# A change to a kernel

A Trainium2 kernel in Tile. Each change is traced through the code before it is run; then its result is given, and at the end why.

## The inputs

From the reference program:

~~~python
D_MODEL = 1024
BATCH = 1
SEQ = 512
DEPTH = 2
N_MIXERS = 2
N_CONV = (DEPTH + 1) // 2
N_ATTN = DEPTH // 2
CONV_WIDTH = 31
N_HEADS = 8
HEAD_DIM = D_MODEL // (2 * N_HEADS)
V_DIM = 2 * HEAD_DIM
Q_BLOCK = 128
NUM_BUCKETS = 32
MAX_EXACT = NUM_BUCKETS // 2
MAX_DISTANCE = 128
D_FF = int(math.ceil(8 * D_MODEL / 3 / 256) * 256)
PLE_DIM = 256
EPS = 1e-6
kernel_name = "hybrid_conformer_diffattn_trunk"
_drawn_inputs = setup_inputs
def setup_inputs(seed: int = 0) -> dict:
    key = jax.random.key(seed)
    ks = iter(jax.random.split(key, 64))
    f32 = jnp.float32
    def nrm(shape, scale):
        return jax.random.normal(next(ks), shape, f32) * scale
    def gain(shape):
        return 1.0 + nrm(shape, 0.05)
    D = D_MODEL
    return {
        "x": nrm((BATCH, SEQ, D), 1.0),
        "p": nrm((DEPTH, BATCH, SEQ, PLE_DIM), 1.0),
        "conv_norm_g": gain((N_CONV, D)),
        "conv_w_pw1": nrm((N_CONV, D, 2 * D), D ** -0.5),
        "conv_b_pw1": nrm((N_CONV, 2 * D), 0.02),
        "conv_dw_w": nrm((N_CONV, CONV_WIDTH, D), CONV_WIDTH ** -0.5),
        "conv_dw_b": nrm((N_CONV, D), 0.02),
        "conv_ln_g": gain((N_CONV, D)),
        "conv_ln_b": nrm((N_CONV, D), 0.02),
        "conv_w_pw2": nrm((N_CONV, D, D), D ** -0.5),
        "conv_b_pw2": nrm((N_CONV, D), 0.02),
        "attn_norm_g": gain((N_ATTN, D)),
        "attn_w_qkv": nrm((N_ATTN, D, 3 * D), D ** -0.5),
        "attn_q_norm_g": gain((N_ATTN, HEAD_DIM)),
        "attn_k_norm_g": gain((N_ATTN, HEAD_DIM)),
        "attn_lambda_q1": nrm((N_ATTN, HEAD_DIM), 0.1),
        "attn_lambda_k1": nrm((N_ATTN, HEAD_DIM), 0.1),
        "attn_lambda_q2": nrm((N_ATTN, HEAD_DIM), 0.1),
        "attn_lambda_k2": nrm((N_ATTN, HEAD_DIM), 0.1),
        "attn_sub_norm_g": gain((N_ATTN, V_DIM)),
        "attn_w_o": nrm((N_ATTN, D, D), D ** -0.5),
        "rel_bias": nrm((NUM_BUCKETS, N_HEADS), 0.5),
        "ffn_norm_g": gain((DEPTH, D)),
        "ffn_w_gate": nrm((DEPTH, D, D_FF), D ** -0.5),
        "ffn_w_up": nrm((DEPTH, D, D_FF), D ** -0.5),
        "ffn_w_down": nrm((DEPTH, D_FF, D), D_FF ** -0.5),
        "ple_norm_g": gain((DEPTH, D)),
        "ple_w_gate": nrm((DEPTH, D, D), D ** -0.5),
        "ple_w_proj": nrm((DEPTH, PLE_DIM, D), PLE_DIM ** -0.5),
    }
def setup_inputs(seed=0):
    import zlib
    import numpy as np
    out = dict(_drawn_inputs(seed))
    spreads = {}
    factors = {'conv_b_pw1': 3.077,
     'conv_ln_b': 3.371,
     'attn_q_norm_g': 3.123,
     'attn_k_norm_g': 3.233,
     'attn_lambda_k1': 2.939,
     'attn_lambda_k2': 4.573,
     'attn_sub_norm_g': 2.749,
     'ple_norm_g': 5.69}
    for name, (base, spread) in spreads.items():
        noise = np.random.default_rng([zlib.crc32(name.encode()), seed]).standard_normal(out[name].shape)
        drawn = base * np.exp(spread * noise) if base else spread * noise
        out[name] = __import__('jax').numpy.asarray(drawn.astype(out[name].dtype))
    for name, factor in factors.items():
        out[name] = (out[name] * factor).astype(out[name].dtype)
    return out
~~~

## The kernel

This version passes the check below.

~~~python
import math
from functools import partial
from contextlib import ExitStack
import numpy as np
import concourse.bass as bass
import concourse.tile as tile
from concourse import mybir
from concourse._compat import with_exitstack
from concourse.masks import make_identity
F32 = mybir.dt.float32
F32R = mybir.dt.float32r
AF = mybir.ActivationFunctionType
ALU = mybir.AluOpType
AX = mybir.AxisListType
PSUM = bass.MemoryType.PSUM
DRAM = bass.MemoryType.DRAM
P = 128
S = 512
D = 1024
NC = D // P
NH = 8
DH = 64
KW = 31
DFF = 2816
FC = DFF // P
PARTS = [(0, 8), (8, 8), (16, 6)]
EPS = 1e-6
LAMBDA_INIT = 0.8 - 0.6 * math.exp(-0.3 * 1)
NEG = -1.0e30
RW = 640
VEC = {}
_at = 0
for _n, _c in (
    ("conv_g", 8), ("b_pw1", 16), ("dw_b", 8), ("ln_g", 8), ("ln_b", 8), ("b_pw2", 8),
    ("attn_g", 8), ("ffn_g0", 8), ("ffn_g1", 8), ("ple_g0", 8), ("ple_g1", 8),
    ("sub_g", 1), ("q_g", 1), ("k_g", 1), ("dw_w", 8 * KW),
):
    VEC[_n] = (_at, _c)
    _at += _c
NV = _at
N_PW1, N_PROJ, N_PW2, N_PLE, N_V, N_QK, N_WO = 16, 2, 8, 8, 8, 16, 8
N_FFN = sum(2 * n + NC for _, n in PARTS)
SHIFT = 2
PE_TAPS = (0, 5, 5, 6, 6, 7, 10, 18)
POOL_TAPS = (12, 11, 11, 11, 11, 11, 10, 5)
@with_exitstack
def trunk(ctx, tc, xT, pT, wts, vec, rel, onehot, lamv, out):
    nc = tc.nc
    V, A, G, T = nc.vector, nc.scalar, nc.gpsimd, nc.tensor
    pool = ctx.enter_context(tc.tile_pool(name="sb", bufs=1))
    psum = ctx.enter_context(tc.tile_pool(name="ps", bufs=1, space=PSUM))
    dram = ctx.enter_context(tc.tile_pool(name="dr", bufs=1, space=DRAM))
    uid = [0]
    def sb(shape, tag, bufs, dt=F32):
        uid[0] += 1
        return pool.tile(shape, dt, tag=tag, name=f"{tag}_{uid[0]}", bufs=bufs)
    def ps(tag, bufs, shape=(P, S)):
        uid[0] += 1
        return psum.tile(list(shape), F32, tag=tag, name=f"{tag}_{uid[0]}", bufs=bufs)
    mm = lambda: ps("mm", 4)
    sc = lambda: ps("sc", 2)
    tp = lambda: ps("tp", 2)
    wk = lambda dt=F32, shape=(P, S): sb(list(shape), "wk", 4, dt)
    big = lambda dt=F32, shape=(P, S): sb(list(shape), "big", 5, dt)
    f = lambda ap: ap.bitcast(F32)
    vt = sb([P, NV], "vec", 1)
    NVA = VEC["dw_w"][0]
    nc.scalar.dma_start(vt[:, :NVA], vec[:, :NVA])
    def col(name, i=0):
        a, _ = VEC[name]
        return vt[:, a + i : a + i + 1]
    ident = sb([P, P], "ident", 1)
    make_identity(nc, ident)
    ones = sb([P, P], "ones", 1)
    V.memset(ones, 1.0)
    mhalf = sb([P, 8], "mhalf", 1)
    V.memset(mhalf, -0.5)
    wnext = [0]
    def weight(n=1024, pieces=1, between=()):
        i = wnext[0]
        wnext[0] += 1
        raw = sb([P, 1024], "wraw", 2)
        hi = sb([P, 1024], "whi", 4, F32R)
        lo = sb([P, 1024], "wlo", 4, F32R)
        for k in range(pieces):
            cut = slice(k * n // pieces, (k + 1) * n // pieces)
            nc.sync.dma_start(raw[:, cut], wts[i, :, cut])
            if k < len(between):
                between[k]()
            A.copy(hi[:, cut], raw[:, cut])
            V.tensor_tensor(lo[:, cut], raw[:, cut], f(hi[:, cut]), ALU.subtract)
        return hi, lo
    def mm3(acc, a, b, first, last):
        (ah, al), (bh, bl) = a, b
        T.matmul(acc, al, bh, start=first, stop=False)
        T.matmul(acc, ah, bl, start=False, stop=False)
        return T.matmul(acc, ah, bh, start=False, stop=last)
    def wpart(w, k):
        return tuple(t[:, k * P : (k + 1) * P] for t in w)
    def both(t):
        return t[0], t[1]
    h = [sb([P, S], f"h{c}", 1) for c in range(NC)]
    def split_scaled(src, scale, hi, lo):
        A.activation(hi, src, AF.Copy, scale=scale)
        V.scalar_tensor_tensor(lo, src, scale, f(hi), ALU.mult, ALU.subtract)
    class Norm:
        def __init__(self, g, acc_engine=None):
            self.g, self.u, self.acc = g, [], sb([P, S], "acc", 1)
            self.eng = acc_engine or G
        def chunk(self, c):
            hi = sb([P, S], f"A{2 * c}", 1, F32R)
            lo = sb([P, S], f"A{2 * c + 1}", 1, F32R)
            split_scaled(h[c], col(self.g, c), hi, lo)
            self.u.append((hi, lo))
            if c == 0:
                A.activation(self.acc, h[c], AF.Square)
            else:
                sq = wk()
                A.activation(sq, h[c], AF.Square)
                self.eng.tensor_tensor(self.acc, self.acc, sq, ALU.add)
        def columns(self):
            t = tp()
            for b in range(4):
                T.matmul(t[:, b : b + 1], self.acc[:, b * P : (b + 1) * P], ones[:, 0:1], start=True, stop=True)
            return rsqrt_cols(t[:, 0:4], 4, 1.0 / D)
        def rows(self):
            r = sb([P, S], "rb", 1)
            A.copy(r, to_rows(self.columns()))
            return r
    def rsqrt_cols(src, n, inv):
        v = sb([P, 8], "v8", 2)
        V.tensor_scalar(v[:, :n], src, inv, EPS, ALU.mult, ALU.add)
        r = sb([P, 8], "r8", 2)
        G.tensor_tensor(r[:, :n], v[:, :n], mhalf[:, :n], ALU.pow)
        return r[:, :n]
    def to_rows(r):
        dg = wk()
        V.tensor_tensor(
            dg.rearrange("p (b t) -> p b t", b=4),
            ident.unsqueeze(1).to_broadcast([P, 4, P]),
            r.unsqueeze(2).to_broadcast([P, 4, P]),
            ALU.mult,
        )
        t = tp()
        T.matmul(t, ones, dg, start=True, stop=True)
        return t
    norm = Norm("conv_g")
    def load(c):
        return lambda: nc.sync.dma_start(h[c], xT[c])
    w0 = weight(pieces=2, between=(load(0),))
    norm.chunk(0)
    w1 = weight(pieces=2, between=(load(1), load(2)))
    pairs = [(w1, w0)]
    for c in range(3, NC):
        load(c)()
    nc.sync.dma_start(vt[:, NVA:], vec[:, NVA:])
    for c in range(1, NC):
        norm.chunk(c)
    NPE = max(PE_TAPS)
    dwh = sb([P, NC, NPE], "dwh", 1, F32R)
    dwl = sb([P, NC, NPE], "dwl", 1, F32R)
    dww = vt[:, VEC["dw_w"][0] : VEC["dw_w"][0] + NC * KW].rearrange("p (c j) -> p c j", c=NC)[:, :, 0:NPE]
    A.copy(dwh, dww)
    V.tensor_tensor(dwl, dww, f(dwh), ALU.subtract)
    def pfeatures(layer):
        raw = sb([P, 1024], "wraw", 2)
        nc.sync.dma_start(raw, pT[layer])
        hi, lo = sb([P, 1024], "C1", 2, F32R), sb([P, 1024], "C2", 2, F32R)
        A.copy(hi, raw)
        V.tensor_tensor(lo, raw, f(hi), ALU.subtract)
        return hi, lo
    def project(ph, m, w, o, step=lambda: None):
        acc = mm()
        for k in range(2):
            mm3(
                acc,
                wpart(w, 2 * (m % 4) + k),
                tuple(t[:, k * S : (k + 1) * S] for t in ph),
                k == 0,
                k == 1,
            )
            step()
        A.copy(o, acc)
        return o
    y = []
    PAD = KW - 1
    ups = {}
    accs = {}
    dgs = [0]
    parts = {}
    last_tap = [None]
    rb = None
    def half(w):
        acc = mm()
        for k in range(NC):
            mm3(acc, wpart(w, k), norm.u[k], k == 0, k == NC - 1)
        return acc
    def wt(c, j):
        return col("dw_w", c * KW + j)
    def pe_taps(c):
        acc = accs[c] = sc()
        if not PE_TAPS[c]:
            return
        uh, ul = parts[c]
        for j in range(PE_TAPS[c]):
            if j % 2 == 0:
                dg = sb([P, 4, P], f"D{dgs[0] % 8}", 1, F32R)
                dgs[0] += 1
            dh, dl = dg[:, j % 2 * 2], dg[:, j % 2 * 2 + 1]
            A.activation(dh, ident, AF.Copy, scale=f(dwh[:, c, j : j + 1]))
            A.activation(dl, ident, AF.Copy, scale=f(dwl[:, c, j : j + 1]))
            last_tap[0] = mm3(
                acc, (dh, dl), (uh[:, j : j + S], ul[:, j : j + S]),
                j == 0, j == PE_TAPS[c] - 1 and c < SHIFT,
            )
        if c >= SHIFT:
            T.matmul(acc, one1, shift[0], start=False, stop=False)
            last_tap[0] = T.matmul(acc, one1, shift[1], start=False, stop=True)
    def other_taps(c):
        up, acc = ups[c], accs[c]
        tap = lambda j: up[:, j : j + S]
        a, b = PE_TAPS[c], PE_TAPS[c] + POOL_TAPS[c]
        pacc = wk()
        for j in range(a, b):
            if j == a:
                A.activation(pacc, tap(j), AF.Identity, scale=wt(c, j), bias=col("dw_b", c))
            else:
                pr = sb([P, S], f"C{2 + j % 2}", 2)
                A.activation(pr, tap(j), AF.Copy, scale=wt(c, j))
                G.tensor_tensor(pacc, pacc, pr, ALU.add)
        if not a:
            V.tensor_scalar(acc, tap(b), wt(c, b), None, ALU.mult)
            b += 1
        for j in range(b, KW):
            V.scalar_tensor_tensor(acc, tap(j), wt(c, j), acc, ALU.mult, ALU.add)
        yc = sb([P, S], f"B{c}", 1)
        V.tensor_tensor(yc, acc, pacc, ALU.add)
        y.append(yc)
    one1 = sb([1, P], "one1", 1, F32R)
    A.copy(one1, ones[0:1, :])
    shift = sb([1, S], "bias", 2, F32R), sb([1, S], "bias", 2, F32R)
    sums = {}
    def moments(c):
        if c == 0:
            t = sums["first"] = tp()
            T.matmul(t, ones, y[0], start=True, stop=True)
            A.activation(shift[0], t[0:1, :], AF.Copy, scale=-1.0 / P)
            V.scalar_tensor_tensor(shift[1], t[0:1, :], -1.0 / P, f(shift[0]), ALU.mult, ALU.subtract)
        if c < SHIFT:
            V.scalar_tensor_tensor(y[c], sums["first"], -1.0 / P, y[c], ALU.mult, ALU.add)
        if c < SHIFT - 1:
            return
        for i in range(SHIFT) if c == SHIFT - 1 else (c,):
            if i == 0:
                sums["sq"] = tp()
            if i == 1:
                sums["mean"] = tp()
            sq = wk()
            A.activation(sq, y[i], AF.Square)
            if i > 0:
                T.matmul(sums["mean"], ones, y[i], start=(i == 1), stop=(i == NC - 1))
            T.matmul(sums["sq"], ones, sq, start=(i == 0), stop=(i == NC - 1))
    for c in range(NC):
        wa, wg = pairs[c]
        if c == 0:
            pg, pa = half(wg), half(wa)
            rb = norm.rows()
        if c + 1 < NC:
            pairs.append((weight(), weight())[::-1])
        if c > 0:
            pg = half(wg)
            pe_taps(c - 1)
            pa = half(wa)
        tg, ta = big(), big()
        V.tensor_tensor(tg, pg, rb, ALU.mult)
        A.activation(tg, tg, AF.Sigmoid, bias=col("b_pw1", 8 + c))
        V.tensor_tensor(ta, pa, rb, ALU.mult)
        up = ups[c] = sb([P, S + PAD], f"C{c % 2}", 2)
        G.memset(up[:, :PAD], 0.0)
        V.scalar_tensor_tensor(up[:, PAD:], ta, col("b_pw1", c), tg, ALU.add, ALU.mult)
        if PE_TAPS[c]:
            parts[c] = sb([P, S + PAD], "wth", 2, F32R), sb([P, S + PAD], "wtl", 2, F32R)
            A.copy(parts[c][0], up)
            V.tensor_tensor(parts[c][1], up, f(parts[c][0]), ALU.subtract)
        if c > 0:
            other_taps(c - 1)
        if c > 1:
            with tc.issue_after(last_tap[0].ins):
                moments(c - 2)
    pe_taps(NC - 1)
    with tc.issue_after(last_tap[0].ins):
        moments(NC - 2)
    other_taps(NC - 1)
    moments(NC - 1)
    vs = sb([P, 8], "v8", 2)
    junk = wk()
    for at, t in ((4, sums["mean"]), (0, sums["sq"])):
        for b in range(4):
            last_sum = V.tensor_tensor_reduce(
                out=junk[:, b * P : (b + 1) * P], in0=t[:, b * P : (b + 1) * P], in1=ident,
                scale=1.0 / D, scalar=0.0, op0=ALU.mult, op1=ALU.add, accum_out=vs[:, at + b : at + b + 1],
            )
    V.tensor_tensor(vs[:, 4:8], vs[:, 4:8], vs[:, 4:8], ALU.mult)
    V.tensor_tensor(vs[:, 0:4], vs[:, 0:4], vs[:, 4:8], ALU.subtract)
    lrow = to_rows(rsqrt_cols(vs[:, 0:4], 4, 1.0))
    with tc.issue_after(last_sum.ins):
        for c in range(NC):
            V.scalar_tensor_tensor(y[c], sums["mean"], -1.0 / D, y[c], ALU.mult, ALU.add)
    pp = []
    ph = pfeatures(0)
    for m in range(NC):
        if m % 4 == 0:
            w = weight()
        with tc.issue_after(last_tap[0].ins):
            pp.append(project(ph, m, w, sb([P, S], f"D{m}", 1)))
    z = []
    for c in range(NC):
        V.tensor_tensor(y[c], y[c], lrow, ALU.mult)
        A.activation(y[c], y[c], AF.Silu, scale=col("ln_g", c), bias=col("ln_b", c))
        hi = sb([P, S], f"A{2 * c}", 1, F32R)
        lo = sb([P, S], f"A{2 * c + 1}", 1, F32R)
        A.copy(hi, y[c])
        V.tensor_tensor(lo, y[c], f(hi), ALU.subtract)
        z.append((hi, lo))
    def linear(n_in, src, consume, group0=1, before=None, after=None):
        m = 0
        while m < NC:
            g = group0 if m == 0 else 1
            ws = [weight(n_in * P) for _ in range(g)]
            accs = [mm() for _ in range(g)]
            for k in range(n_in):
                if before:
                    before(k)
                for w_, a_ in zip(ws, accs):
                    mm3(a_, wpart(w_, k), src[k], k == 0, k == n_in - 1)
                    if after:
                        after()
            for i in range(g):
                consume(m + i, accs[i])
            m += g
    norm = Norm("ffn_g0")
    def add_conv(m, acc):
        V.scalar_tensor_tensor(h[m], acc, col("b_pw2", m), h[m], ALU.add, ALU.add)
        norm.chunk(m)
    linear(NC, z, add_conv, 3)
    def ffn(norm, after):
        rb = None
        for at, (f0, n) in enumerate(PARTS):
            hid = []
            for i in range(n):
                wg, wu = weight(), weight()
                pg, pu = mm(), mm()
                for k in range(NC):
                    mm3(pg, wpart(wg, k), norm.u[k], k == 0, k == NC - 1)
                for k in range(NC):
                    mm3(pu, wpart(wu, k), norm.u[k], k == 0, k == NC - 1)
                if rb is None:
                    rb = norm.rows()
                tg, tu = big(), big()
                V.tensor_tensor(tg, pg, rb, ALU.mult)
                A.activation(tg, tg, AF.Silu)
                V.tensor_tensor(tu, pu, rb, ALU.mult)
                V.tensor_tensor(tu, tu, tg, ALU.mult)
                hl = sb([P, 2, S], f"B{i}", 1, F32R)
                A.copy(hl[:, 0], tu)
                V.tensor_tensor(hl[:, 1], tu, f(hl[:, 0]), ALU.subtract)
                hid.append((hl[:, 0], hl[:, 1]))
            def add(m, acc):
                V.tensor_tensor(h[m], acc, h[m], ALU.add)
                if at == len(PARTS) - 1:
                    after.chunk(m)
            linear(n, hid, add, 2)
    def ple(norm, pp, after):
        rb = []
        def gate(m, acc):
            if not rb:
                rb.append(norm.rows())
            t = big()
            V.tensor_tensor(t, acc, rb[0], ALU.mult)
            A.activation(t, t, AF.Sigmoid)
            V.tensor_tensor(t, t, pp[m], ALU.mult)
            V.tensor_tensor(h[m], h[m], t, ALU.add)
            after(m)
        linear(NC, norm.u, gate)
    n2 = Norm("ple_g0")
    ffn(norm, n2)
    norm = Norm("attn_g")
    ple(n2, pp, norm.chunk)
    rl = sb([33, NH], "rl", 1)
    V.memset(rl, 1.0)
    nc.scalar.dma_start(rl[0:32, :], rel)
    oh = sb([33, RW], "C0", 2)
    nc.scalar.dma_start(oh, onehot)
    brow = sb([NH, RW], "C1", 2)
    for k in range(2):
        t = tp()
        T.matmul(t[0:NH, 0 : RW // 2], rl, oh[:, k * (RW // 2) : (k + 1) * (RW // 2)], start=True, stop=True)
        V.tensor_copy(brow[:, k * (RW // 2) : (k + 1) * (RW // 2)], t[0:NH, 0 : RW // 2])
    scr = dram.tile([NH, RW], F32, tag="scr", name="scr")
    nc.scalar.dma_start(scr, brow)
    def bias(hd):
        b = sb([P, S], "bias", 2)
        nc.scalar.dma_start(b, bass.AP(scr.tensor, scr.offset + hd * RW, [[1, P], [1, S]]))
        return b
    lv = wk(F32, (P, 4, DH))
    nc.scalar.dma_start(lv, bass.AP(lamv.tensor, lamv.offset, [[0, P], [DH, 4], [1, DH]]))
    V.tensor_tensor(lv[:, 0:2], lv[:, 0:2], lv[:, 2:4], ALU.mult)
    lam = sb([P, 4], "lam", 1)
    V.tensor_reduce(out=lam[:, 0:2], in_=lv[:, 0:2], op=ALU.add, axis=AX.X)
    A.activation(lam[:, 0:2], lam[:, 0:2], AF.Exp)
    V.tensor_tensor(lam[:, 2:3], lam[:, 1:2], lam[:, 0:1], ALU.subtract)
    V.tensor_scalar(lam[:, 3:4], lam[:, 2:3], -LAMBDA_INIT, None, ALU.add)
    mlam = lam[:, 3:4]
    gains = sb([P, 2], "gains", 1)
    V.tensor_scalar(gains[:, 0:1], col("q_g"), float(DH) ** -0.5, None, ALU.mult)
    V.tensor_scalar(gains[:, 1:2], col("sub_g"), 1.0 - LAMBDA_INIT, None, ALU.mult)
    u = norm.u
    rcol = [None]
    def slab():
        ws = [weight() for _ in range(4)]
        return [
            tuple(t[:, j * S : (j + 1) * S] for t in ws[k])
            for k in range(4)
            for j in range(2)
        ]
    def tokens(ws, tb, between=()):
        acc = mm()
        for k in range(NC):
            a = tuple(t[:, tb * P : (tb + 1) * P] for t in u[k])
            mm3(acc, a, ws[k], k == 0, k == NC - 1)
            if k < len(between) and between[k]:
                between[k]()
        if rcol[0] is None:
            r = sb([P, 4], "rcol", 1)
            V.tensor_copy(r, norm.columns())
            rcol[0] = r
        return acc, rcol[0][:, tb : tb + 1]
    val = {}
    for s in range(2):
        ws = slab()
        for tb in range(4):
            acc, r = tokens(ws, tb)
            vt_ = sb([P, 4, 2, P], f"B{4 * s + tb}", 1, F32R)
            a3 = acc.rearrange("p (h d) -> p h d", h=4)
            A.activation(vt_[:, :, 0, :], a3, AF.Copy, scale=r)
            V.scalar_tensor_tensor(vt_[:, :, 1, :], a3, r, f(vt_[:, :, 0, :]), ALU.mult, ALU.subtract)
            for i in range(4):
                val[4 * s + i, tb] = vt_[:, i].rearrange("p a d -> p (a d)")
    qk = {}
    def unit(pair, ws, tb, between):
        if tb == 0:
            qk[pair] = [sb([P, 2, S], f"C{i}", 2, F32R) for i in range(4)]
        acc, r = tokens(ws, tb, between)
        q = big()
        A.activation(q, acc, AF.Copy, scale=r)
        sq = wk()
        G.tensor_tensor(sq, q, q, ALU.mult)
        ss = sb([P, 8], "v8", 2)
        V.tensor_reduce(out=ss, in_=sq.rearrange("p (g d) -> p g d", g=8), op=ALU.add, axis=AX.X)
        rs = rsqrt_cols(ss, 8, 1.0 / DH)
        q3 = q.rearrange("p (g d) -> p g d", g=8)
        G.tensor_tensor(q3, q3, rs.unsqueeze(2).to_broadcast([P, 8, DH]), ALU.mult)
        return pair, tb, q
    def unit_end(pair, tb, q):
        qh, ql, kh, kl = qk[pair]
        t = tp()
        for i in range(4):
            T.transpose(t[:, i * P : (i + 1) * P], q[:, i * P : (i + 1) * P], ident)
        t4 = t.rearrange("p (h c t) -> p h c t", h=2, c=2)
        for c, g, hi, lo in ((0, gains[:, 0:1], qh, ql), (1, col("k_g"), kh, kl)):
            cut = slice(tb * P, (tb + 1) * P)
            A.activation(hi[:, :, cut], t4[:, :, c], AF.Copy, scale=g)
            V.scalar_tensor_tensor(lo[:, :, cut], t4[:, :, c], g, f(hi[:, :, cut]), ALU.mult, ALU.subtract)
    biases = {}
    state = {}
    def stage_s(hd, qb):
        if qb == 0:
            biases[hd] = bias(hd)
        b = biases[hd]
        n = (qb + 1) * P
        brev = bass.AP(b.tensor, b.offset + (S - 1) - (S - n), [list(b.ap[0]), [-1, n]])
        qh, ql, kh, kl = qk[hd // 2]
        i = hd % 2
        es, st = [], sb([P, 8], "st", 4)
        for c in range(2):
            rows = slice(c * DH, (c + 1) * DH)
            cut = slice(qb * P, (qb + 1) * P)
            acc = sc()
            mm3(
                acc[:, :n],
                (qh[rows, i, cut], ql[rows, i, cut]),
                (kh[rows, i, 0:n], kl[rows, i, 0:n]),
                True, True,
            )
            e = big()
            V.tensor_tensor_reduce(
                out=e[:, :n], in0=acc[:, :n], in1=brev, scale=-1.0, scalar=3.0e38,
                op0=ALU.add, op1=ALU.min, accum_out=st[:, c : c + 1],
            )
            A.activation(e[:, :n], e[:, :n], AF.Exp, scale=-1.0, bias=st[:, c : c + 1], accum_out=st[:, 2 + c : 3 + c])
            es.append(e)
        V.reciprocal(st[:, 4:6], st[:, 2:4])
        V.tensor_tensor(st[:, 6:7], st[:, 5:6], mlam, ALU.mult)
        V.tensor_scalar(es[1][:, :n], es[1][:, :n], st[:, 6:7], None, ALU.mult)
        V.scalar_tensor_tensor(es[0][:, :n], es[0][:, :n], st[:, 4:5], es[1][:, :n], ALU.mult, ALU.add)
        state[hd, qb] = es[0]
    def stage_t(hd, qb):
        w_ = state[hd, qb]
        n = (qb + 1) * P
        t = tp()
        for k in range(qb + 1):
            T.transpose(t[:, k * P : (k + 1) * P], w_[:, k * P : (k + 1) * P], ident)
        hi, lo = sb([P, S], "wth", 2, F32R), sb([P, S], "wtl", 2, F32R)
        A.copy(hi[:, :n], t[:, :n])
        V.tensor_tensor(lo[:, :n], t[:, :n], f(hi[:, :n]), ALU.subtract)
        state[hd, qb] = hi, lo
    oacc = {}
    osb = {}
    def stage_a(hd, qb):
        if qb % 2 == 0:
            oacc[hd, qb // 2] = mm()
        o = oacc[hd, qb // 2][:, (qb % 2) * 2 * P : (qb % 2 + 1) * 2 * P]
        hi, lo = state[hd, qb]
        for k in range(qb + 1):
            cut = slice(k * P, (k + 1) * P)
            T.matmul(o, hi[:, cut], val[hd, k], start=(k == 0), stop=False)
            T.matmul(o[:, 0:P], lo[:, cut], val[hd, k][:, 0:P], start=False, stop=(k == qb))
        if qb % 2 == 1:
            if qb == 1:
                osb[hd] = sb([P, S], f"D{hd}", 1)
            half = osb[hd][:, (qb // 2) * 2 * P : (qb // 2 + 1) * 2 * P].rearrange("p (a d) -> p a d", a=2)
            t4 = oacc[hd, qb // 2].rearrange("p (a c d) -> p a c d", a=2, c=2)
            A.copy(half, t4[:, :, 1])
            V.tensor_tensor(half, t4[:, :, 0], half, ALU.add)
        if qb == 3:
            o_ = osb[hd]
            sq = wk()
            A.activation(sq, o_, AF.Square)
            ss = sb([P, 8], "v8", 2)
            V.tensor_reduce(out=ss[:, 0:4], in_=sq.rearrange("p (g d) -> p g d", g=4), op=ALU.add, axis=AX.X)
            rs = rsqrt_cols(ss[:, 0:4], 4, 1.0 / P)
            o3 = o_.rearrange("p (g d) -> p g d", g=4)
            G.tensor_tensor(o3, o3, rs.unsqueeze(2).to_broadcast([P, 4, P]), ALU.mult)
    ot = {}
    def stage_o(hd):
        t = tp()
        for i in range(4):
            T.transpose(t[:, i * P : (i + 1) * P], osb[hd][:, i * P : (i + 1) * P], ident)
        hi = sb([P, S], f"A{2 * hd}", 1, F32R)
        lo = sb([P, S], f"A{2 * hd + 1}", 1, F32R)
        split_scaled(t, gains[:, 1:2], hi, lo)
        ot[hd] = (hi, lo)
    todo = [(hd, qb) for hd in range(NH) for qb in range(4)]
    stages = []
    for n in range(len(todo) + 3):
        for stage, at in ((stage_s, n), (stage_t, n - 2), (stage_a, n - 3)):
            if 0 <= at < len(todo):
                stages.append((n, partial(stage, *todo[at])))
    def take(n):
        got, stages[:n] = [s for _, s in stages[:n]], []
        return got
    waiting = None
    for pair in range(4):
        ws = slab()
        for tb in range(4):
            between = take(6) if 4 * pair + tb > 4 else [None] * 6
            if waiting:
                between.append(partial(unit_end, *waiting))
            waiting = unit(pair, ws, tb, between)
    unit_end(*waiting)
    done = [0]
    def step():
        if stages:
            n, s = stages.pop(0)
            s()
        else:
            n = 99
        while done[0] < NH and (n - 6) // 4 > done[0]:
            stage_o(done[0])
            done[0] += 1
    ph = pfeatures(1)
    pp = []
    for m in range(NC):
        if m % 4 == 0:
            w = weight()
        step()
        if m < 4:
            o = sb([P, S], f"D{m}", 1)
        elif m % 2 == 0:
            o2 = sb([P, 2, S], "C0" if m == 4 else "C3", 2)
            o = o2[:, 0]
        else:
            o = o2[:, 1]
        pp.append(project(ph, m, w, o, step))
    def heads_until(k):
        while done[0] <= k:
            step()
    norm = Norm("ffn_g1")
    def add_attn(m, acc):
        V.tensor_tensor(h[m], acc, h[m], ALU.add)
        norm.chunk(m)
    linear(NC, ot, add_attn, 2, heads_until, step)
    n2 = Norm("ple_g1")
    ffn(norm, n2)
    def store(m):
        nc.sync.dma_start(out[m], h[m])
    ple(n2, pp, store)
def _stationary(w):
    k, n = w.shape
    return w.reshape(k // P, P, n // P, P).transpose(2, 1, 0, 3).reshape(n // P, P, k)
def _moving(w):
    return w.reshape(4, 2, P, S).transpose(0, 2, 1, 3).reshape(4, P, 2 * S)
def _onehot():
    i = np.arange(RW)
    n = i - (P - 1)
    m = np.maximum(n, 1).astype(np.float32)
    large = 16 + (np.log(m / np.float32(16)) / np.float32(math.log(8)) * np.float32(16)).astype(np.int32)
    b = np.where(n < 16, np.maximum(n, 0), np.minimum(large, 31))
    oh = np.zeros((33, RW), np.float32)
    keep = n >= 0
    oh[b[keep], i[keep]] = 1.0
    oh[32, ~keep] = NEG
    return oh
def _layout(a):
    def pad(t):
        return np.concatenate([t, np.zeros(t.shape[:2] + (1024 - t.shape[2],), t.dtype)], 2) if t.shape[2] < 1024 else t
    tiles = []
    pw1 = _stationary(a["conv_w_pw1"][0])
    for c in range(NC):
        tiles += [pw1[8 + c], pw1[c]]
    def proj(i):
        t = _stationary(a["ple_w_proj"][i])
        return [t[4 * j : 4 * j + 4].transpose(1, 0, 2).reshape(P, 1024) for j in range(2)]
    def ffn(i):
        g, u = _stationary(a["ffn_w_gate"][i]), _stationary(a["ffn_w_up"][i])
        r = []
        for f0, n in PARTS:
            for c in range(f0, f0 + n):
                r += [g[c], u[c]]
            r += list(pad(_stationary(a["ffn_w_down"][i][f0 * P : (f0 + n) * P])))
        return r
    tiles += proj(0)
    tiles += list(_stationary(a["conv_w_pw2"][0]))
    tiles += ffn(0)
    tiles += list(_stationary(a["ple_w_gate"][0]))
    qkv = a["attn_w_qkv"][0]
    for s in range(2):
        tiles += list(_moving(qkv[:, 2 * D + s * S : 2 * D + (s + 1) * S]))
    for pr in range(4):
        cols = []
        for hd in (2 * pr, 2 * pr + 1):
            cols += [qkv[:, hd * P : (hd + 1) * P], qkv[:, D + hd * P : D + (hd + 1) * P]]
        tiles += list(_moving(np.concatenate(cols, 1)))
    tiles += proj(1)
    tiles += list(_stationary(a["attn_w_o"][0]))
    tiles += ffn(1)
    tiles += list(_stationary(a["ple_w_gate"][1]))
    def chunks(v):
        return v.reshape(-1, P).T
    vecs = {
        "conv_g": a["conv_norm_g"][0], "b_pw1": a["conv_b_pw1"][0], "dw_b": a["conv_dw_b"][0],
        "ln_g": a["conv_ln_g"][0], "ln_b": a["conv_ln_b"][0], "b_pw2": a["conv_b_pw2"][0],
        "attn_g": a["attn_norm_g"][0], "ffn_g0": a["ffn_norm_g"][0], "ffn_g1": a["ffn_norm_g"][1],
        "ple_g0": a["ple_norm_g"][0], "ple_g1": a["ple_norm_g"][1], "sub_g": a["attn_sub_norm_g"][0],
        "q_g": np.tile(a["attn_q_norm_g"][0], 2), "k_g": np.tile(a["attn_k_norm_g"][0], 2),
    }
    cols = [chunks(vecs[n]) for n in VEC if n != "dw_w"]
    cols.append(a["conv_dw_w"][0].T.reshape(NC, P, KW).transpose(1, 0, 2).reshape(P, NC * KW))
    return {
        "xT": a["x"][0].T.reshape(NC, P, S),
        "pT": a["p"][:, 0].transpose(0, 2, 1).reshape(2, 2, P, S).transpose(0, 2, 1, 3).reshape(2, P, 2 * S),
        "wts": np.stack(tiles),
        "vec": np.concatenate(cols, 1),
        "rel": a["rel_bias"],
        "onehot": _onehot(),
        "lamv": np.stack([a[f"attn_lambda_{n}"][0] for n in ("q1", "q2", "k1", "k2")]),
    }
def kernel(**inputs):
    import concourse.bacc as bacc
    from concourse.bass_utils import run_bass_kernel_spmd
    arrays = {k: np.ascontiguousarray(v) for k, v in _layout({k: np.asarray(v) for k, v in inputs.items()}).items()}
    nc = bacc.Bacc("TRN2", target_bir_lowering=False, num_devices=1)
    ins = {
        k: nc.dram_tensor(f"in_{k}", v.shape, mybir.dt.from_np(v.dtype), kind="ExternalInput").ap()
        for k, v in arrays.items()
    }
    out = nc.dram_tensor("out_t", (NC, P, S), F32, kind="ExternalOutput").ap()
    with tile.TileContext(nc, schedule_with_timeline_sim=True) as tc:
        trunk(tc, *ins.values(), out)
    r = run_bass_kernel_spmd(nc, [{f"in_{k}": v for k, v in arrays.items()}], core_ids=[0])
    got = np.asarray(r.results[0]["out_t"])
    return np.ascontiguousarray(got.reshape(D, S).T)[None]
~~~

## The check

Each version is built for the chip and then run in the instruction-level simulator with its race detector on. The run must end, and the outputs must be finite and agree with the reference within bounds. A version can fail by a data race, a semaphore race, a deadlock, NaN or inf, wrong values, a read of memory that it has not written, or a refusal by the build. The simulator fills memory that was never written with NaN and refuses most reads of bytes that still belong to an earlier tile. Tile gives a tile its slot at its first write; tiles of one tag take their slots in the order in which the code first writes them, while other ready work may be reordered; a deadlock over slots is found when the kernel is built. The race detector takes semaphore waits and drains, with what follows from them, as order. Queue order serves between TensorE's matmuls and transposes, except in the row-tile case below; on another engine it does not order a compute instruction's write after an earlier compute instruction's read, whatever the distance. It also counts as data races, when nothing orders them, two engines on one PSUM bank and 32-partition quadrant, reads included; two matmuls from different row tiles of one tiling mode into one bank and quadrant; and two Pool instructions in which different Q7 cores both read or both write the same 16 partitions, the cores being counted from each operand's start partition. A wait on an engine's compute instruction covers its earlier compute instructions. Most reads of SBUF or PSUM bytes last written under another tensor's name are refused, padding included.

## Change 1, to the kernel above

~~~diff
--- before.py
+++ after.py
@@ -127,9 +127,10 @@
             r = sb([P, S], "rb", 1)
             A.copy(r, to_rows(self.columns()))
             return r
+    last_v = [None]
     def rsqrt_cols(src, n, inv):
         v = sb([P, 8], "v8", 2)
-        V.tensor_scalar(v[:, :n], src, inv, EPS, ALU.mult, ALU.add)
+        last_v[0] = V.tensor_scalar(v[:, :n], src, inv, EPS, ALU.mult, ALU.add)
         r = sb([P, 8], "r8", 2)
         G.tensor_tensor(r[:, :n], v[:, :n], mhalf[:, :n], ALU.pow)
         return r[:, :n]
@@ -284,11 +285,14 @@
             V.tensor_tensor(parts[c][1], up, f(parts[c][0]), ALU.subtract)
         if c > 0:
             other_taps(c - 1)
-        if c > 1:
+        if c == 2:
+            moments(0)
+        elif c > 3:
             with tc.issue_after(last_tap[0].ins):
-                moments(c - 2)
+                moments(c - 3)
     pe_taps(NC - 1)
     with tc.issue_after(last_tap[0].ins):
+        moments(NC - 3)
         moments(NC - 2)
     other_taps(NC - 1)
     moments(NC - 1)
@@ -296,14 +300,14 @@
     junk = wk()
     for at, t in ((4, sums["mean"]), (0, sums["sq"])):
         for b in range(4):
-            last_sum = V.tensor_tensor_reduce(
+            V.tensor_tensor_reduce(
                 out=junk[:, b * P : (b + 1) * P], in0=t[:, b * P : (b + 1) * P], in1=ident,
                 scale=1.0 / D, scalar=0.0, op0=ALU.mult, op1=ALU.add, accum_out=vs[:, at + b : at + b + 1],
             )
     V.tensor_tensor(vs[:, 4:8], vs[:, 4:8], vs[:, 4:8], ALU.mult)
     V.tensor_tensor(vs[:, 0:4], vs[:, 0:4], vs[:, 4:8], ALU.subtract)
     lrow = to_rows(rsqrt_cols(vs[:, 0:4], 4, 1.0))
-    with tc.issue_after(last_sum.ins):
+    with tc.issue_after(last_v[0].ins):
         for c in range(NC):
             V.scalar_tensor_tensor(y[c], sums["mean"], -1.0 / D, y[c], ALU.mult, ALU.add)
     pp = []
@@ -314,14 +318,15 @@
         with tc.issue_after(last_tap[0].ins):
             pp.append(project(ph, m, w, sb([P, S], f"D{m}", 1)))
     z = []
-    for c in range(NC):
-        V.tensor_tensor(y[c], y[c], lrow, ALU.mult)
-        A.activation(y[c], y[c], AF.Silu, scale=col("ln_g", c), bias=col("ln_b", c))
-        hi = sb([P, S], f"A{2 * c}", 1, F32R)
-        lo = sb([P, S], f"A{2 * c + 1}", 1, F32R)
-        A.copy(hi, y[c])
-        V.tensor_tensor(lo, y[c], f(hi), ALU.subtract)
-        z.append((hi, lo))
+    with tc.manual_schedule(engines={V.engine, A.engine}):
+        for c in range(NC + 2):
+            if c < NC:
+                V.tensor_tensor(y[c], y[c], lrow, ALU.mult)
+                A.activation(y[c], y[c], AF.Silu, scale=col("ln_g", c), bias=col("ln_b", c))
+                z.append((sb([P, S], f"A{2 * c}", 1, F32R), sb([P, S], f"A{2 * c + 1}", 1, F32R)))
+                A.copy(z[c][0], y[c])
+            if c >= 2:
+                V.tensor_tensor(z[c - 2][1], y[c - 2], f(z[c - 2][0]), ALU.subtract)
     def linear(n_in, src, consume, group0=1, before=None, after=None):
         m = 0
         while m < NC:
@@ -342,7 +347,8 @@
     def add_conv(m, acc):
         V.scalar_tensor_tensor(h[m], acc, col("b_pw2", m), h[m], ALU.add, ALU.add)
         norm.chunk(m)
-    linear(NC, z, add_conv, 3)
+    with tc.issue_after(last_v[0].ins):
+        linear(NC, z, add_conv, 3)
     def ffn(norm, after):
         rb = None
         for at, (f0, n) in enumerate(PARTS):
~~~

### Trace

1. The hunks, in order.
- `rsqrt_cols` stores its `V.tensor_scalar` in a new list `last_v`; no bytes change.
- In the conv loop, `moments(0)` is called at c=2 with no `issue_after`, nothing at c=3, `moments(c - 3)` for c>3, and `moments(NC - 3)` after the loop. Touched: tags `tp` (2 PSUM banks), `wk` (4), `bias` (2), `B{c}`.
- `last_sum` is dropped, and the mean subtraction is ordered after `last_v[0]`.
- The LayerNorm loop goes into `tc.manual_schedule(engines={V.engine, A.engine})`, with the `lo` subtraction two trips late. Touched: `A0`..`A15`, `B0`..`B7`, one `tp` bank.
- The pw2 `linear` is wrapped in `issue_after(last_v[0].ins)`.

2. Coverage of `moments`. By hand: c=2 gives 0; c=3 none; c=4 gives 1; c=5 gives 2; c=6 gives 3; c=7 gives 4. After the loop come 5, 6 and, after `other_taps(7)`, 7. Each index occurs once, in ascending order. `moments(k)` needs `y[k]`, which `other_taps(k)` appends at trip k+1: y[0] at c=1, y[1] at c=2, y[4] at c=5, y[5] at c=6, y[6] at c=7. Every list read finds its element.

3. Is `shift` written before its first reader? `pe_taps(2)` is the first with `c >= SHIFT`, and runs at trip c=3: `T.matmul(acc, one1, shift[0], ...)`. `moments(0)` is traced at the end of trip c=2 and writes both shift tiles in full, [1,512]. Had the general delay of three applied to it as well, `moments(0)` would have come at c=3 after `pe_taps(2)`; the special branch `if c == 2` prevents exactly that.

4. Are y[0] and y[1] shifted exactly once? `moments(0)` subtracts `sums["first"]`/128 from y[0]; `moments(1)`, now at c=4, does the same to y[1]. `if c < SHIFT - 1: return` returns only for 0. For c=1 the inner loop runs i=0, 1 and starts `sq` at i=0 and `mean` at i=1. y[2] onward get the shift through the PE row. y[0]'s share of `mean` is zero by construction, so leaving out i=0 there is consistent. Statistics are unchanged.

5. Do the two `tp` slots deadlock or overlap? `norm.rows()` at c=0 uses both and frees them. `first` takes one at c=2. From c=2 to c=4 no other `tp()` is written: `pe_taps` uses `sc`, `half` uses `mm`. At c=4, `sq` takes the other, and `mean` takes the one of `first` after y[1]'s subtraction, which is traced earlier in the same call and depends only on y[1] and `first`. After that, `lrow`'s `tp()` waits for `sq` to be released by its four reduces. The reduces need only the finished sums. No wait points forward.

6. Does the accumulation survive the delay? `mean` has start at i=1 and stop at i=7; `sq` start at i=0 and stop at i=7. Each has its own bank, so one start flag cannot clear the other's bits; the Trainium skill's PSUM page says the clear covers the bank and quadrants written. Within each tile the trips stay ascending, and dependences on the same tile plus TensorE program order keep the start first.

7. Could the `wk` pool of 4 jam? In trip c=4 first writes are `pacc(3)`, then `sq(0)`, `sq(1)`; in c=5 `pacc(4)`, `sq(2)`. The squares are released by TensorE matmuls placed after `last_tap`, the last of `pe_taps(3)` at c=4. Those taps need `shift`, `parts[3]` and an `sc` slot freed by `other_taps(1)`, all traced earlier. At the end, `moments(5)` and `moments(6)` put two squares behind `pe_taps(7)`, then `other_taps(7)` wants a `pacc`. `pe_taps(7)` needs the `sc` bank of channel 5, freed by `other_taps(5)`, not by anything in `other_taps(7)`. The chain runs one way.

8. `issue_after` with `last_tap[0]`: the branch c>3 is reached after `pe_taps(1)` has set it, so it is never None. `moments(0)` without the edge has its data dependence on y[0], which holds its matmul regardless of queue position.

9. Does `last_v[0]` name the right instruction? At the mean subtraction, the latest `rsqrt_cols` is the one inside `lrow = to_rows(...)`; its `tensor_scalar` depends on `vs`, hence on both sums. The subtraction is therefore on VectorE after it. Nothing before that `tensor_scalar` reads the subtracted y, so no cycle. The edge adds no sync, and data order on y stays with tile tracking: the squares and the sum matmuls read y[c] before the write.

10. The wrapped `linear`: only VectorE instructions get the edge, namely the `wlo` subtractions, `add_conv` and none of the ScalarE/Pool work. `last_v` is not reassigned inside, since `chunk` never calls `rsqrt_cols`. Could a `wraw` buffer held until `last_v` block something `last_v` needs? The conv weights and the two projection weights are traced earlier and take their slots earlier, and `last_v` needs no later weight. No cycle forms.

11. The manual block by hand. VectorE order: mult0, mult1, mult2, sub0, mult3, sub1, ..., mult7, sub5, sub6, sub7. ScalarE order: silu0, copy0, silu1, copy1, ... Trip 0 makes the pair `A0`/`A1`; `copy` writes `z[0][0]`; sub0 at trip 2 reads y[0] and `z[0][0]`, and writes `z[0][1]`. Trips 8 and 9 do sub6 and sub7. All eight `lo` tiles are written before `linear` reads them. Is y[0] overwritten before sub0? Silu0 is its last write until the ffn `B` tiles, traced later.

12. Can that fixed order hang? mult c needs `lrow` and the mean-subtracted y[c]; silu c needs mult c; copy c needs silu c and the `A{2c}` slot; sub c needs copy c and the `A{2c+1}` slot. Both slots free when the last `half` calls finish, which `y[7]` already requires. Every dependency points to an earlier position in one of the two queues. The block's `lrow` and `dg` come before it, outside it. The definition of `manual_schedule` is not printed; the verdict rests on the written order being feasible, which it is.

13. Cross-engine order: y[c] goes VectorE write, ScalarE in-place write, ScalarE read, VectorE read. Tile emits semaphores for those, and the interleaving removes none. `lrow` in PSUM is read by VectorE alone. New operands are old instruction forms with the same shapes; no tag or buffer size grows.

14. Weighing: no fault found. The riskiest accesses are the `shift` read at c=3 and the late `lo` write. The first is closed by `if c == 2: moments(0)`, the second by `range(NC + 2)` with `if c >= 2`. The residual doubt is how the builder treats the manual block. The version is expected to build and to agree with the reference.

Verdict before the run: it passes the check (chance of passing: 85 in 100).

### Result

The version passed the check.

## Why change 1 passed

A near version read memory that it had not written, or went out of bounds:

~~~text
RuntimeError: Attempt to read data for sbuf tensor bias_46_170 (id: 51) accessed memory that's uninitialized
~~~

From that version to this one:

~~~diff
--- before.py
+++ after.py
@@ -286,5 +286,7 @@
         if c > 0:
             other_taps(c - 1)
-        if c > 2:
+        if c == 2:
+            moments(0)
+        elif c > 3:
             with tc.issue_after(last_tap[0].ins):
                 moments(c - 3)
~~~

The change delays `moments`, and `moments(0)` is the only writer of the two `shift` tiles. `pe_taps(c)` reads them once `c >= SHIFT`, in `T.matmul(acc, one1, shift[0], start=False, stop=False)`; the first such call is `pe_taps(2)`, in trip c=3. In each trip `pe_taps(c - 1)` comes before the `moments` call.

The near version had `if c > 2:` with `moments(c - 3)`, so `moments(0)` came at the end of trip c=3, after `pe_taps(2)` had already been written. Its message names `bias_46_170`, a tile of tag `bias`. Names carry the count of `sb` and `ps` calls, and the 46th call makes `shift[0]`; its only reader written before `moments(0)` is the first of the two closing matmuls of `pe_taps(2)`, though the message does not name the reader.

Here `if c == 2:` calls `moments(0)` one trip earlier, so both `shift` tiles are written in full before that read, and `elif c > 3` keeps `moments(1)` to `moments(4)` in trips 4 to 7, as in the near version. The message shows the deciding rule at work: most reads of uninitialised memory are refused, this one among them. The code supplies the order.

The rest of the change keeps its producers first: each late `lo` subtraction follows its `hi` copy, and `range(NC + 2)` writes all eight.

On a chip. No chip run of this version is shown, and a pass in the simulator leaves that open.

The trace in hindsight. Step 3 decided it, and named the very mistake of the near version: a general delay of three puts `moments(0)` after `pe_taps(2)`.

Step 10 holds, but its list is terse: "namely the `wlo` subtractions, `add_conv` and none of the ScalarE/Pool work". `add_conv` also calls `norm.chunk(m)`, whose `split_scaled` issues a VectorE `scalar_tensor_tensor`; eight of these get the edge too. The conclusion stands, since `last_v[0]` needs none of them.

Step 12 notes that the definition of `manual_schedule` is not printed, and how the builder treats the manual block stayed a doubt in step 14. The pass settles that doubt for this build, as well as the slot questions of steps 5 and 7.

To carry over. When a software-pipelined call is delayed by a trip, find every tile that the call alone writes and compare the trip of its first reader with the new trip of the write. A first call that seeds a constant may have to stay early while the rest move.
